# A change to a kernel

A Trainium2 kernel in Tile. Each change is traced through the code before it is run; then its result is given, and at the end why.

## The inputs

From the reference program:

~~~python
D_MODEL = 2048
BATCH = 1
SEQ = 1024
DEPTH = 1
DEC_BATCH = 1
DEC_SEQ = 32
PAST_LEN = 2048
CHUNK = 64
D_MIX = D_MODEL
W_GROUP = D_MIX // 4
W_A = W_GROUP
P_A = 64
H_A = W_A // P_A
N_A = 128
G_A = 2
K_A = 4
CONV_DIM_A = W_A + 2 * G_A * N_A
W_B = W_GROUP
D_B = 64
H_B = W_B // D_B
Q_BLOCK = 128
W_C = W_GROUP
H_C = 4
DH_C = W_C // H_C
K_C = 4
W_D = D_MIX - W_A - W_B - W_C
K_D = 31
SPLIT_SIZES = (W_A, CONV_DIM_A, H_A, W_B, W_B, W_B, W_B, W_C, W_C, H_C, H_C, W_D, W_D, W_D)
IN_COLS = sum(SPLIT_SIZES)
ALPHA = (2 * DEPTH) ** 0.25
BETA = (8 * DEPTH) ** -0.25
EPS = 1e-5
kernel_name = "hybrid_streaming_encoder_step"
~~~

The reference program's inputs, by name, type and shape:

~~~text
x_prompt: float32 [1, 1024, 2048]
x_sample: float32 [1, 32, 2048]
cache_k: float32 [1, 1, 2048, 8, 64]
cache_v: float32 [1, 1, 2048, 8, 64]
state_conv_a: float32 [1, 1, 3, 1024]
state_ssm: float32 [1, 1, 8, 64, 128]
state_conv_c: float32 [1, 1, 3, 512]
state_mlstm_c: float32 [1, 1, 4, 128, 128]
state_mlstm_n: float32 [1, 1, 4, 128]
state_mlstm_m: float32 [1, 1, 4]
state_conv_d: float32 [1, 1, 30, 512]
c_prompt: float32 [1, 2048]
c_sample: float32 [1, 2048]
w_mod: float32 [1, 2048, 6144]
b_mod: float32 [1, 6144]
w_in: float32 [1, 2048, 6160]
conv_a_w: float32 [1, 4, 1024]
conv_a_b: float32 [1, 1024]
dt_bias: float32 [1, 8]
a_log: float32 [1, 8]
d_skip: float32 [1, 8]
norm_a_w: float32 [1, 512]
conv_c_w: float32 [1, 4, 512]
conv_c_b: float32 [1, 512]
wq_c: float32 [1, 4, 128, 128]
wk_c: float32 [1, 4, 128, 128]
wv_c: float32 [1, 4, 128, 128]
ig_bias: float32 [1, 4]
fg_bias: float32 [1, 4]
norm_c_w: float32 [1, 512]
skip_c: float32 [1, 512]
conv_d_w: float32 [1, 31, 512]
conv_d_b: float32 [1, 512]
ln_d_g: float32 [1, 512]
ln_d_b: float32 [1, 512]
w_out: float32 [1, 2048, 2048]
ln_g: float32 [1, 2048]
ln_b: float32 [1, 2048]
~~~

## The kernel

This version passes the check below. Parts that the changes do not touch are left out, as marked.

~~~python
import concourse.bass as bass
import concourse.tile as tile
from concourse import mybir
from concourse._compat import with_exitstack
from concourse.masks import make_identity
F32 = mybir.dt.float32
F32R = mybir.dt.float32r
AF = mybir.ActivationFunctionType
ALU = mybir.AluOpType
PSUM = bass.MemoryType.PSUM
DRAM = bass.MemoryType.DRAM
P = 128
D = 2048
KD = D // P
SMP = 32
PAST = 2048
EPS = 1e-5
ALPHA = 2.0 ** 0.25
QSCALE = 0.125
KSCALE = 128.0 ** -0.5
CLAMP = 80.0
_CST = {}
# ... lines 23 to 31 left out
NCST = _n
T_ZA, T_XA, T_BA, T_CA = 0, 4, 8, 10
T_Q, T_K, T_V, T_G = 12, 16, 20, 24
T_XC, T_ZC = 28, 32
T_AD, T_BD, T_GD = 36, 40, 44
ORDER = (
# ... lines 38 to 47 left out
SLOT = 608
@with_exitstack
def step_kernel(ctx, tc, xp, xs, cst, wmss, wmg, bgate, win, wsm, wout, lng, lnb, ck, cv,
# ... lines 51 to 54 left out
    cp = ctx.enter_context(tc.tile_pool(name="cp", bufs=1))
    up = ctx.enter_context(tc.tile_pool(name="up", bufs=KD))
    wp = ctx.enter_context(tc.tile_pool(name="wp", bufs=3))
    io = ctx.enter_context(tc.tile_pool(name="io", bufs=20))
    wk = ctx.enter_context(tc.tile_pool(name="wk", bufs=13))
    sp = ctx.enter_context(tc.tile_pool(name="sp", bufs=2))
    dp = ctx.enter_context(tc.tile_pool(name="dp", bufs=1, space=DRAM))
    ps_ip = ctx.enter_context(tc.tile_pool(name="ps_ip", bufs=3, space=PSUM))
    ps_z = ctx.enter_context(tc.tile_pool(name="ps_z", bufs=2, space=PSUM))
    ps_s = ctx.enter_context(tc.tile_pool(name="ps_s", bufs=2, space=PSUM))
    ps_a = ctx.enter_context(tc.tile_pool(name="ps_a", bufs=1, space=PSUM))
    uid = [0]
    def nm(s):
        uid[0] += 1
        return f"{s}_{uid[0]}"
    def IO(s="io"):
        return io.tile([P, SLOT], F32, tag="io", name=nm(s))
    def WK(s="wk", shape=None):
        return wk.tile(shape or [P, SLOT], F32, tag="wk", name=nm(s))
    def ZT(s="z"):
        return ps_z.tile([P, 512], F32, tag="z", name=nm(s))
    def ST(s="s"):
        return ps_s.tile([P, 512], F32, tag="s", name=nm(s))
    def AT(s="a"):
        return ps_a.tile([P, 512], F32, tag="a", name=nm(s))
    def SM(w, s="sm", bufs=2, tag=None):
        return sp.tile([P, w], F32, tag=tag or f"sm_{s}", name=nm(s), bufs=bufs)
    def g4(ap, n):
        return ap.rearrange("p (a b) -> p a b", a=n)
    V = nc.vector
    A = nc.scalar
    G = nc.gpsimd
    T = nc.tensor
    cs = cp.tile([P, NCST], F32, name="cs")
    nc.sync.dma_start(cs, cst)
    def C(name, i=0, n=1):
        o, w = _CST[name]
        return cs[:, o + i:o + i + n]
    ident = cp.tile([P, P], F32, name="ident")
    make_identity(nc, ident)
    ones = cp.tile([P, P], F32, name="ones")
    G.memset(ones, 1.0)
    tri = cp.tile([P, P], F32, name="tri")
    G.affine_select(out=tri, in_=ones, pattern=[[1, P]], compare_op=ALU.is_ge, fill=0.0,
                    base=0, channel_multiplier=-1)
    eps = cp.tile([P, 1], F32, name="eps")
    G.memset(eps, EPS)
    mhalf = cp.tile([P, 1], F32, name="mhalf")
    G.memset(mhalf, -0.5)
    sel1 = cp.tile([P, 64], F32, name="sel1")
    sel2 = cp.tile([P, 64], F32, name="sel2")
    tmpsel = cp.tile([P, 64], F32, name="tmpsel")
    for sel, (s0, s1) in ((sel1, (0, 16)), (sel2, (32, 48))):
        G.affine_select(out=sel, in_=ones[:, :64], pattern=[[-1, 64]], compare_op=ALU.is_equal,
                        fill=0.0, base=-s0, channel_multiplier=1)
        G.affine_select(out=tmpsel, in_=ones[:, :64], pattern=[[-1, 64]], compare_op=ALU.is_equal,
                        fill=0.0, base=-s1, channel_multiplier=1)
        G.tensor_tensor(sel, sel, tmpsel, op=ALU.add)
    sgn = cp.tile([P, 1], F32, name="sgn")
    G.memset(sgn, 1.0)
    G.memset(sgn[32:64, :], -1.0)
    sbias = cp.tile([P, 1], F32, name="sbias")
    G.tensor_tensor(sbias, C("rb"), sgn, op=ALU.mult)
    mulc = cp.tile([P, 1], F32, name="mulc")
    A.activation(mulc, C("ral"), AF.Exp)
    V.tensor_scalar(mulc, mulc, -1.0, None, op0=ALU.mult)
    cT = g4(C("cT", 0, 32), KD)
    cpad = cp.tile([P, 2 * KD + 30], F32, name="cpad")
    V.memset(cpad[:, 2 * KD:], 0.0)
    V.tensor_copy(cpad[:, 0:2 * KD], C("cT", 0, 32))
    sel2c = cp.tile([P, 2], F32, name="sel2c")
    G.tensor_tensor(sel2c, ident[:, 0:2], ident[:, 32:34], op=ALU.add)
    G.tensor_tensor(sel2c, sel2c, ident[:, 64:66], op=ALU.add)
    G.tensor_tensor(sel2c, sel2c, ident[:, 96:98], op=ALU.add)
    mhi = cp.tile([6, 1], F32, name="mhi")
    mlo = cp.tile([6, 1], F32, name="mlo")
    G.affine_select(out=mhi, in_=ones[0:6, 0:1], pattern=[[0, 1]], compare_op=ALU.is_ge, fill=0.0,
                    base=2, channel_multiplier=-1)
    V.tensor_scalar(mlo, mhi, -1.0, 1.0, op0=ALU.mult, op1=ALU.add)
    sel64 = cp.tile([P, 64], F32, name="sel64")
    G.tensor_tensor(sel64, ident[:, 0:64], ident[:, 64:128], op=ALU.add)
    shiftH = cp.tile([P, KD, 2], F32R, name="shiftH")
    shiftL = cp.tile([P, KD, 2], F32R, name="shiftL")
    biasT = cp.tile([P, 49, 2], F32, name="biasT")
    scale1 = cp.tile([P, KD, 2], F32, name="scale1")
    ca_car = cp.tile([P, 8, 3], F32, name="ca_car")
    cc_car = cp.tile([P, 4, 3], F32, name="cc_car")
    cd_car = cp.tile([P, 4, 30], F32, name="cd_car")
    cas_o = cp.tile([P, 8, 3], F32, name="cas_o")
    ccs_o = cp.tile([P, 4, 3], F32, name="ccs_o")
    cds_o = cp.tile([P, 4, 30], F32, name="cds_o")
    hstate = [cp.tile([P, 256], F32, name=f"hst{g}") for g in range(2)]
    cnst = [cp.tile([P, 130], F32, name=f"cn{h}") for h in range(4)]
    mcar = cp.tile([64, 1], F32, name="mcar")
    ksc = dp.tile([4, P, 512], F32, name="ksc")
    vsc = dp.tile([4, P, 512], F32, name="vsc")
    ysc = [dp.tile([KD, P, 544], F32, name=f"ysc{h}") for h in range(2)]
    gsc = dp.tile([2, D], F32, name="gsc")
    usc = dp.tile([KD, P, 512], F32, name="usc")
    gpk = [dp.tile([4, P, 544], F32, name=f"gpk{h}") for h in range(2)]
    def behind(ins, other):
        if other is not None:
            tc.add_manual_dep(ins.ins, other.ins.name, mybir.DependencyInfo(
                mybir.DependencyClass.NoSync, mybir.DependencyReason.DATA), reason="order")
        return ins
    inorder = tc.keep_in_program_order
    begun = [None]
    def mod_sum(o, kq, ws):
        for i in (3, 0, 1, 2):
            c0 = 2 * (4 * kq + i)
            yield T.matmul(o[32 * i:32 * i + 32], cpad[:, c0:c0 + 32], ws[i][:, 0:512], start=(kq == 0),
                           stop=(kq == 3), skip_group_check=True)
    def mod_group(g, part):
        o = ZT("mod")
        for kq in range(4):
            ws = []
            for i in range(4):
                wr = IO("wmr")
                nc.sync.dma_start(wr[:, 0:512], wmss[g, 4 * kq + i, part])
                ws.append(wr)
                if i < 3:
                    yield 1
            with tc.high_priority():
                after = None
                for mm in mod_sum(o, kq, ws):
                    after = behind(mm, after)
            yield 1
        mod_columns(g, part, o, lambda i: i)
    def mod_columns(g, part, o, pin):
        pc = ST("modc")
        mr = WK("mr")
        V.tensor_copy(mr[:, 0:512], o)
        for j in range(4):
            pin(T.matmul(pc[:, 2 * j:2 * j + 2], mr[:, j * P:(j + 1) * P], sel2c, start=True, stop=True))
        ks = slice(4 * g, 4 * g + 4)
        if part == 1:
            V.scalar_tensor_tensor(scale1[:, ks, :], g4(pc[:, 0:8], 4), 1.0,
                                   C("bmod", 16 + 4 * g, 4).to_broadcast([P, 4, 2]), op0=ALU.add, op1=ALU.add)
        else:
            sh = SM(8, "shf")
            V.tensor_tensor(g4(sh, 4), g4(pc[:, 0:8], 4), C("bmod", 4 * g, 4).to_broadcast([P, 4, 2]), op=ALU.add)
            V.tensor_copy(shiftH[:, ks, :], g4(sh, 4))
            V.tensor_tensor(shiftL[:, ks, :], g4(sh, 4), shiftH[:, ks, :].bitcast(F32), op=ALU.subtract)
            for k in range(4 * g, 4 * g + 4):
                shift_columns(0, k)
    def load_norm(src, rows, keep):
        tiles = []
        for q in range(4):
            if keep and q < 3:
                t = up.tile([P, 546], F32, tag=("uh", "ul")[(len(keep) + q) % 2], name=nm("x"))
            else:
                t = (IO if keep else WK)("x")
            d = nc.sync.dma_start(t[:rows, 0:512], src[:, q * 512:(q + 1) * 512])
            if keep:
                inorder(d)
            tiles.append(t)
        st = SM(24, "bst", 3)
        for q in range(4):
            V.bn_stats(st[:rows, q * 6:(q + 1) * 6], tiles[q][:rows, 0:512])
        mv = SM(2, "bmv", 10)
        V.bn_aggr(mv[:rows], st[:rows])
        rs = SM(1, "brs", 10)
        A.activation(rs[:rows], mv[:rows, 1:2], AF.Sqrt, bias=eps[:rows])
        V.reciprocal(rs[:rows], rs[:rows])
        if keep:
            nb = SM(1, "bnb", 3)
            V.scalar_tensor_tensor(nb[:rows], mv[:rows, 0:1], -1.0, rs[:rows], op0=ALU.mult, op1=ALU.mult)
            for q in range(4):
                A.activation(tiles[q][:rows, 0:512], tiles[q][:rows, 0:512], AF.Identity, bias=nb[:rows],
                             scale=rs[:rows])
        return tiles, mv, rs
    U = {}
    def new_u(h, k):
        U[h, k] = (up.tile([P, 546], F32R, tag="uh", name=nm("uh")), up.tile([P, 546], F32R, tag="ul", name=nm("ul")))
        return U[h, k]
    def shift_columns(h, k):
        uh, ul = U[h, k]
        G.tensor_copy(uh[:, 0:2], shiftH[:, k, :].bitcast(F32))
        G.tensor_copy(ul[:, 0:2], shiftL[:, k, :].bitcast(F32))
    def build_u0(xts, k):
        uh, ul = new_u(0, k)
        uf = WK("uf")
        q, o = divmod(k, 4)
        pt = ST("xt")
        for t in range(4):
            inorder(T.transpose(pt[:, t * P:(t + 1) * P], xts[t][0][q][:, o * P:(o + 1) * P], ident))
        pt2 = AT("xt2")
        inorder(T.transpose(pt2[:, 0:SMP], xts[4][0][q][0:SMP, o * P:(o + 1) * P], ident[0:SMP, 0:SMP]))
        for pp, n, c0, j in ((pt, 512, 0, 0), (pt2, SMP, 512, 1)):
            A.activation(uf[:, c0:c0 + n], pp[:, 0:n], AF.Copy, scale=scale1[:, k, j:j + 1])
        V.tensor_copy(uh[:, 2:546], uf[:, 0:544])
        return (G.tensor_tensor(ul[:, 514:546], uf[:, 512:544], uh[:, 514:546].bitcast(F32), op=ALU.subtract),
                V.tensor_tensor(ul[:, 2:514], uf[:, 0:512], uh[:, 2:514].bitcast(F32), op=ALU.subtract))
    def prepare_u1(sts, k):
        xk = WK("xk")
        x4 = g4(xk[:, 0:512], 4)
        nc.sync.dma_start(x4, xp[512:, k * P:(k + 1) * P].rearrange("(t r) c -> r t c", r=P))
        for t in range(4):
            V.tensor_scalar(x4[:, t, :], x4[:, t, :], sts[t][1][:, 0:1], sts[t][2], op0=ALU.subtract, op1=ALU.mult)
        yield 1
        pt = ST("xt")
        for t in range(4):
            T.transpose(pt[:, t * P:(t + 1) * P], x4[:, t, :], ident)
        uf = WK("uf")
        A.activation(uf[:, 0:512], pt, AF.Copy, scale=scale1[:, k, 0:1])
        nc.sync.dma_start(usc[k], uf[:, 0:512])
    def build_u1(k):
        with tc.high_priority():
            uf = WK("uf")
            nc.sync.dma_start(uf[:, 0:512], usc[k])
            uh, ul = new_u(1, k)
            A.copy(uh[:, 2:514], uf[:, 0:512])
            V.tensor_tensor(ul[:, 2:514], uf[:, 0:512], uh[:, 2:514].bitcast(F32), op=ALU.subtract)
            shift_columns(1, k)
    def split_w(src, shape, pool=None):
        wr = wp.tile(shape, F32, tag="wr", name=nm("wr"), bufs=2)
        nc.sync.dma_start(wr, src)
        p, th, tl = (pool, "io", "io") if pool else (wp, "wh", "wl")
        wh = p.tile(shape, F32R, tag=th, name=nm("wh"))
        wl = p.tile(shape, F32R, tag=tl, name=nm("wl"))
        A.copy(wh, wr)
        V.tensor_tensor(wl, wr, wh.bitcast(F32), op=ALU.subtract)
        return wh, wl, wr
    def spans(h, shift):
        if h == 0:
            return ((0, 0, 2, 274), (274, 272, 0, 272)) if shift else ((2, 0, 0, 272), (274, 272, 0, 272))
        return ((0, 0, 2, 258), (258, 256, 0, 256)) if shift else ((2, 0, 0, 512),)
    def col_tile(h, tid, shift=None):
        if shift is None:
            shift = h == 0
        src = win[tid]
        with tc.high_priority():
            w = [split_w(src[:, q * 1024:(q + 1) * 1024].rearrange("p (a b) -> p a b", a=8), [P, 8, P])
                 for q in range(2)]
        res = []
        sp_ = spans(h, shift)
        for i, (c0, t0, o, n) in enumerate(sp_):
            pt = ps_ip.tile([P, 512], F32, tag="ip", name=nm("ip"))
            for k in range(KD):
                uh, ul = U[h, k]
                wh, wl, _ = w[k // 8]
                T.matmul(pt[:, 0:n], wh[:, k % 8, :], uh[:, c0:c0 + n], start=(k == 0), stop=False)
                T.matmul(pt[:, 0:n], wh[:, k % 8, :], ul[:, c0:c0 + n], start=False, stop=False)
                T.matmul(pt[:, 0:n], wl[:, k % 8, :], uh[:, c0:c0 + n], start=False, stop=(k == KD - 1))
                if (i, k) == ((0, KD - 1) if len(sp_) > 1 else (0, 7)):
                    yield 1
# ... lines 301 to 305 left out
    def evac(res, fn, tid, gap=0, base=0):
        with tc.high_priority():
            for pt, t0, n in res:
                m = min(n, 512 - t0)
                fn(base + t0, pt[:, 0:m], biasT[:, tid, 0:1])
                if n > m:
                    fn(base + 512 + gap, pt[:, m:n], biasT[:, tid, 1:2])
    def act_to(dst, func):
        def fn(o, p, b):
            A.activation(dst[:, o:o + p.shape[1]], p, func, bias=b)
        return fn
    def dve_to(dst):
        def fn(o, p, b):
            V.tensor_scalar(dst[:, o:o + p.shape[1]], p, b, None, op0=ALU.add)
        return fn
    R = {}
    def narrow(h):
        w = 544 if h == 0 else 512
        wb, hi = [], []
        with tc.high_priority():
            for q in range(2):
                wr = wp.tile([P, 8, P], F32, tag="wr", name=nm("wr"), bufs=2)
                nc.sync.dma_start(wr, wsm[:, q * 1024:(q + 1) * 1024].rearrange("p (a b) -> p a b", a=8))
                b_ = wp.tile([P, 8, P], F32R, tag="wh", name=nm("wb"))
                h_ = wp.tile([P, 8, P], F32R, tag="wl", name=nm("whi"))
                A.copy(b_, wr)
                V.tensor_copy(h_, wr)
                for c in (16, 48, 80):
                    V.tensor_tensor(b_[:, :, c:c + 8], wr[:, :, c:c + 8], h_[:, :, c:c + 8].bitcast(F32),
                                    op=ALU.subtract)
                    V.tensor_scalar(h_[:, :, c:c + 8], wr[:, :, c:c + 8], 0.0, None, op0=ALU.mult)
                wb.append(b_)
# ... lines 338 to 340 left out
        for c0, t0, o, n in spans(h, h == 0):
            pt = ps_ip.tile([P, 512], F32, tag="ip", name=nm("ipn"))
            for k in range(KD):
                uh, ul = U[h, k]
                T.matmul(pt[:, 0:n], wb[k // 8][:, k % 8, :], uh[:, c0:c0 + n], start=(k == 0), stop=False)
                T.matmul(pt[:, 0:n], hi[k // 8][:, k % 8, :], ul[:, c0:c0 + n], start=False, stop=(k == KD - 1))
            if o:
                V.tensor_copy(biasT[:, 48, :], pt[:, 0:o])
# ... lines 349 to 352 left out
        for c0, n in ((0, 512),) if h else ((0, 272), (272, 272)):
            p1 = ST("sel1")
            T.matmul(p1[0:64, 0:n], sel1, raw[:, c0:c0 + n], start=True, stop=True)
            A.activation(v[0:64, c0:c0 + n], p1[0:64, 0:n], AF.Identity, bias=sbias[0:64], scale=sgn[0:64])
            p2 = ST("sel2")
            T.matmul(p2[0:64, 0:n], sel2, raw[:, c0:c0 + n], start=True, stop=True)
            A.activation(irow[0:64, c0:c0 + n], p2[0:64, 0:n], AF.Identity, bias=C("rig")[0:64])
        r = slice(0, 64)
        e = WK("e")
# ... lines 362 to 366 left out
        A.activation(ln[r, 0:w], w1[r, 0:w], AF.Ln)
        V.scalar_tensor_tensor(w1[r, 0:w], w1[r, 0:w], -1.0, e[r, 0:w], op0=ALU.add, op1=ALU.subtract)
        V.tensor_tensor(ln[r, 0:w], ln[r, 0:w], w1[r, 0:w], op=ALU.subtract)
        V.scalar_tensor_tensor(v[r, 0:w], v[r, 0:w], 0.0, ln[r, 0:w], op0=ALU.max, op1=ALU.add)
        ad = e
        V.tensor_scalar(ad[r, 0:w], v[r, 0:w], mulc[r], None, op0=ALU.mult)
        acu = w1
        for c0 in range(0, w, P):
# ... lines 375 to 388 left out
        bm = sp.tile([64, 5, 130], F32, tag="bm", name=nm("bm"), bufs=1)
        for c in range(nch):
            c0 = c * P
            n = P if c < 4 else SMP
            V.tensor_tensor(bm[f, c, 0:n], acu[f, c0:c0 + n], m[f, c0:c0 + n], op=ALU.subtract)
            if c == 4:
                V.tensor_copy(bm[f, c, 128:129], C("rm0")[f])
# ... lines 396 to 401 left out
        if h == 0:
            V.memset(bm[f, 4, SMP:128], 0.0)
            V.tensor_copy(mprev0[f], m[f, 511:512])
        V.memset(bm[f, 0:nch, 129:130], 0.0)
        acd = dp.tile([8, 544], F32, name=f"acd{h}")
        bmd = dp.tile([4, nch, 130], F32, name=f"bmd{h}")
        nc.sync.dma_start(acd[:, 0:w], acu[0:8, 0:w])
        nc.sync.dma_start(bmd, bm[f, 0:nch, :])
        V.tensor_tensor(acu[f, 0:w], irow[f, 0:w], acu[f, 0:w], op=ALU.subtract)
        col = sp.tile([P, 5, 32], F32, tag="col", name=nm("col"), bufs=2)
        for c in range(nch):
            c0 = c * P
            n = P if c < 4 else SMP
            pc = ST("rt")
            T.transpose(pc[0:n, 0:64], acu[0:64, c0:c0 + n], ident[0:64, 0:64])
# ... lines 417 to 420 left out
            V.tensor_copy(col[0:n, c, 20:24], pc[0:n, 96:100])
            A.activation(col[0:n, c, 20:24], col[0:n, c, 20:24], AF.Exp, scale=-1.0)
        R[h] = (acd, bmd, col)
    mprev0 = cp.tile([64, 1], F32, name="mprev0")
    def conv_in(h, tap, car, st, j):
        t = IO("cin")
        if h == 0:
            V.memset(t[:, 0:tap - 1], 0.0)
            V.tensor_copy(t[:, tap - 1 + 512:2 * (tap - 1) + 512], st)
        else:
            V.tensor_copy(t[:, 0:tap - 1], car[:, j, :])
        return t
    def conv_run(h, t, tap, wname, j, bname):
        acc = IO("cv")
        n = 512 if h == 1 else 512 + tap - 1 + SMP
        V.tensor_scalar(acc[:, 0:n], t[:, 0:n], C(wname, j * tap), C(bname, j), op0=ALU.mult, op1=ALU.add)
        for i in range(1, tap):
            V.scalar_tensor_tensor(acc[:, 0:n], t[:, i:i + n], C(wname, j * tap + i), acc[:, 0:n],
                                   op0=ALU.mult, op1=ALU.add)
        return acc
    def conv_keep(h, t, tap, car, so, j):
        p = tap - 1
        G.tensor_copy(car[:, j, :], t[:, 512:512 + p])
        if h == 0:
            G.tensor_copy(so[:, j, :], t[:, 512 + p + SMP:512 + 2 * p + SMP])
    YA = {}
    def a_unit(h, g):
        tiles = {}
        for name, tid, j in (("B", T_BA + g, 4 + g), ("C", T_CA + g, 6 + g),
                             ("x0", T_XA + 2 * g, 2 * g), ("x1", T_XA + 2 * g + 1, 2 * g + 1)):
# ... lines 451 to 456 left out
            A.activation(acc[:, 0:n], acc[:, 0:n], AF.Silu)
            tiles[name] = acc
            yield 1
        zs = []
        for j in range(2):
            res = yield from col_tile(h, T_ZA + 2 * g + j)
            zt = IO("za")
            evac(res, act_to(zt, AF.Silu), T_ZA + 2 * g + j, gap=3)
            zs.append(zt)
            yield 1 + j
        acd, bmd, col = R[h]
        yg = [IO("yg") for _ in range(2)]
        if h == 0:
            for t in yg:
                V.memset(t[:, 512:515], 0.0)
        H = hstate[g]
        nch = 5 if h == 0 else 4
        def weights(c, n, cc):
# ... lines 475 to 479 left out
            wss = SM(4, "wss", 3)
            V.tensor_tensor(wss[0:n], bca[0:n, :, n - 1], col[0:n, c, 4 * g:4 * g + 4], op=ALU.subtract)
            A.activation(wss[0:n], wss[0:n], AF.Exp)
            px = ST("px")
            T.transpose(px[0:n, 0:128], tiles["x0"][:, cc], ident)
            T.transpose(px[0:n, 128:256], tiles["x1"][:, cc], ident)
            T.transpose(px[0:n, 256:384], tiles["B"][:, cc], ident)
            xd = WK("xd", [P, 2, 256])
            V.tensor_tensor(g4(xd[0:n, 0, :], 4), g4(px[0:n, 0:256], 4),
# ... lines 489 to 491 left out
            bt = sp.tile([P, P], F32, tag="bt", name=nm("bt"))
            A.copy(bt[0:n], px[0:n, 256:384])
            pg = ST("pg")
            T.matmul(pg[0:n, 0:n], tiles["B"][:, cc], tiles["C"][:, cc], start=True, stop=True)
            gt = sp.tile([P, P], F32, tag="gt", name=nm("gt"))
            V.tensor_tensor(gt[0:n, 0:n], pg[0:n, 0:n], tri[0:n, 0:n], op=ALU.mult)
            L = WK("L", [P, 4, P])
            for hh in range(4):
                V.tensor_scalar(L[0:n, hh, 0:n], bca[0:n, hh, 0:n], col[0:n, c, 4 * g + hh:4 * g + hh + 1], CLAMP,
                                op0=ALU.subtract, op1=ALU.min)
            A.activation(L[0:n, :, 0:n], L[0:n, :, 0:n], AF.Exp)
            G.tensor_tensor(L[0:n, :, 0:n], L[0:n, :, 0:n],
# ... lines 504 to 507 left out
            A.activation(ce[:, :, 0:n], bca[:, :, 0:n], AF.Exp)
            G.tensor_tensor(ce[:, :, 0:n], ce[:, :, 0:n], tiles["C"][:, None, cc].to_broadcast([P, 4, n]), op=ALU.mult)
            return L, xd, bt, el, ce
        def outputs(c, n, cc, L, xd, bt, el, ce):
            first = h == 0 and c == 0
            Hc = H
            if c == 4:
                Hc = sp.tile([P, 256], F32, tag="hs", name=nm("hs"), bufs=1)
# ... lines 516 to 528 left out
            for j in range(2):
                V.scalar_tensor_tensor(yg[j][:, cc], tiles[f"x{j}"][:, cc], C("dsk", 2 * g + j),
                                       py[:, j * P:j * P + n], op0=ALU.mult, op1=ALU.add)
            pst = ST("pst")
# ... lines 533 to 543 left out
        for c in range(nch + 1):
            done, todo = todo, None
            if c < nch:
                n = P if c < 4 else SMP
                c0 = c * P if c < 4 else 515
                cc = slice(c0, c0 + n)
# ... lines 550 to 558 left out
        YA[h, g] = yg
    def rsq(dst, src, scale):
        A.activation(dst, src, AF.Sqrt, bias=eps, scale=scale)
        V.reciprocal(dst, dst)
    def add4(tiles, n):
        s = WK("sum")
        G.tensor_tensor(s[:, 0:n], tiles[0][:, 0:n], tiles[1][:, 0:n], op=ALU.add)
        G.tensor_tensor(s[:, 0:n], s[:, 0:n], tiles[2][:, 0:n], op=ALU.add)
        G.tensor_tensor(s[:, 0:n], s[:, 0:n], tiles[3][:, 0:n], op=ALU.add)
        return s
    def sum_channels(s, n):
        out = []
        for c0 in range(0, n, 512):
            m = min(512, n - c0)
            pt = ST("sum")
            T.matmul(pt[:, 0:m], ones, s[:, c0:c0 + m], start=True, stop=True)
            out.append((pt, c0, m))
        return out
    def put_y(h, row, t, gap):
        nc.sync.dma_start(ysc[h][row, :, 0:512], t[:, 0:512])
        if h == 0:
            nc.sync.dma_start(ysc[h][row, :, 512:544], t[:, 512 + gap:544 + gap])
    def a_finish(h):
# ... lines 582 to 589 left out
        yield 1
        rs = WK("rs")
        for pt, c0, m in sum_channels(su, n):
            rsq(rs[:, c0:c0 + m], pt[:, 0:m], 1.0 / 512)
        yield 1
        for j, t in enumerate(ys):
            V.scalar_tensor_tensor(t[:, 0:n], t[:, 0:n], C("naw", j), rs[:, 0:n], op0=ALU.mult, op1=ALU.mult)
            put_y(h, j, t, 3)
    def stick(z, rows, nk, diag, carry):
        s = WK("s")
        kp = WK("kp")
        A.activation(s[0:rows, 0:nk], z, AF.Sigmoid, scale=QSCALE)
        A.activation(kp[0:rows, 0:nk], z, AF.Sigmoid, scale=-QSCALE)
        if diag is not None:
            diag(s, kp)
        pr = WK("pr")
        init = 1.0
        if carry is not None:
            A.copy(pr[0:rows, nk:nk + 1], carry[0:rows, 0:1])
            init = carry[0:rows, 0:1]
        V.tensor_tensor_scan(pr[0:rows, 0:nk][:, ::-1], kp[0:rows, 0:nk][:, ::-1], kp[0:rows, 0:nk][:, ::-1],
                             initial=init, op0=ALU.mult, op1=ALU.bypass)
        m = nk - 1 if carry is None else nk
        V.tensor_tensor(s[0:rows, 0:m], s[0:rows, 0:m], pr[0:rows, 1:m + 1], op=ALU.mult)
        return s, pr
    SQ = {}
    def parts(t, name, n=512):
        th = io.tile([P, 512], F32R, tag="io", name=nm(name + "h"))
        tl = io.tile([P, 512], F32R, tag="io", name=nm(name + "l"))
        A.copy(th, t[:, 0:n])
        V.tensor_tensor(tl, t[:, 0:n], th.bitcast(F32), op=ALU.subtract)
        return th, tl
    def products(out, x, y, start, stop):
        T.matmul(out, x[0], y[0], start=start, stop=False)
        T.matmul(out, x[0], y[1], start=False, stop=False)
        T.matmul(out, x[1], y[0], start=False, stop=stop)
    def b_gate(p):
        res = yield from col_tile(0, T_G + p, False)
        keep_gate(p, res)
        yield 2
    def keep_gate(p, res):
        t = WK("graw")
        with tc.high_priority():
            for pt, t0, n in res:
                A.copy(t[:, t0:t0 + n], pt)
        nc.sync.dma_start(gpk[0][p], t[:, 0:544])
    def b_unit(h, p):
        n = 544 if h == 0 else 512
        tt = {}
        for name, tid in (("q", T_Q + p), ("k", T_K + p), ("v", T_V + p)):
            res = yield from col_tile(h, tid)
            t = IO(name)
            evac(res, act_to(t, AF.Identity) if name == "q" else dve_to(t), tid)
            tt[name] = t
            yield 2 if (h, name) == (0, "v") else 1
# ... lines 645 to 661 left out
        if h == 0:
# ... lines 663 to 667 left out
            vs = sp.tile([SMP, P], F32, tag="vs", name=nm("vs"), bufs=4)
# ... lines 669 to 673 left out
            qb = sp.tile([P, SMP], F32, tag="qb", name=nm("qb"), bufs=2)
            G.tensor_copy(qb, q[:, 512:544])
            ks = sp.tile([P, SMP], F32, tag="ks", name=nm("ks"), bufs=4)
# ... lines 677 to 686 left out
            def diag(s, kp):
                b = slice(i * P, (i + 1) * P)
                G.affine_select(out=s[:, b], in_=s[:, b], pattern=[[-1, P]], compare_op=ALU.is_gt,
                                fill=0.0, base=0, channel_multiplier=1)
                G.affine_select(out=kp[:, b], in_=kp[:, b], pattern=[[-1, P]], compare_op=ALU.is_gt,
                                fill=1.0, base=0, channel_multiplier=1)
# ... lines 693 to 747 left out
    def b_sample(gq):
# ... lines 749 to 751 left out
        def diag(s, kp):
            for b in range(4):
                r = slice(32 * b, 32 * b + 32)
                G.affine_select(out=s[r, 0:SMP], in_=s[r, 0:SMP], pattern=[[-1, SMP]], compare_op=ALU.is_gt,
                                fill=0.0, base=0, channel_multiplier=1)
                G.affine_select(out=kp[r, 0:SMP], in_=kp[r, 0:SMP], pattern=[[-1, SMP]], compare_op=ALU.is_gt,
                                fill=1.0, base=0, channel_multiplier=1)
# ... lines 759 to 800 left out
        ys = sp.tile([P, 64], F32, tag="ysb", name=nm("ysb"), bufs=1)
        V.tensor_copy(ys, pa[:, 0:64])
        pt = ST("yst")
        T.transpose(pt[0:64, 0:P], ys, ident)
        yt = sp.tile([64, P], F32, tag="ysc", name=nm("ysc"), bufs=1)
# ... lines 806 to 809 left out
    def c_unit(h, hd):
# ... lines 811 to 844 left out
        if h == 0:
            v1s = sp.tile([SMP, 130], F32, tag="v1s", name=nm("v1s"), bufs=1)
            G.memset(v1s[:, 128:130], 1.0)
            pv2 = ST("pvc2")
            T.matmul(pv2[0:SMP, 0:P], xt[:, 518:550], wq[:, 2, :], start=True, stop=True)
            V.tensor_copy(v1s[:, 0:128], pv2[0:SMP, 0:P])
            bms = sp.tile([P, 1, 130], F32, tag="bms", name=nm("bms"), bufs=1)
            nc.sync.dma_start(bms, bmd[None, hd, 4:5, :].to_broadcast([P, 1, 130]))
            lists.append((4, 1, v1s, bms))
        hT = IO("hT")
        yield 1
        def back(hn, o, L):
            ph = ST("ph")
            T.transpose(ph[:, 0:L], hn[0:L], ident[0:L, 0:L])
            A.copy(hT[:, o:o + L], ph[:, 0:L])
        todo = None
        for cf, nn, v1t, bmt in lists:
            L = P if cf < 4 else SMP
# ... lines 863 to 867 left out
            W = WK("W", [P, 4, P])
# ... lines 869 to 876 left out
            for c in range(nn):
                A.activation(ge[:, c, 0:L], bmt[:, c, 0:L], AF.Exp, bias=bmt[:, c, 128:129])
            gl = SM(4, "gl", 2)
            V.tensor_copy(gl[:, 0:nn], ge[:, 0:nn, L - 1])
# ... lines 881 to 889 left out
            for c in range(nn):
                A.activation(ws[0:L, c:c + 1], col[0:L, cf + c, 8 + hd:9 + hd], AF.Exp, bias=bmt[0:L, c, L - 1:L])
            kw = WK("kw", [P, 4, P])
            for c in range(nn):
                V.tensor_scalar(kw[0:L, c, :], pk[0:L, c * P:(c + 1) * P], ws[0:L, c:c + 1], None, op0=ALU.mult)
            if cf == 4:
                CN = sp.tile([P, 130], F32, tag="cns", name=nm("cns"), bufs=1)
                nc.sync.dma_start(CN[:, 0:128], mcT[:, hd * P:(hd + 1) * P])
                V.tensor_copy(CN[:, 128:129], C("mn", hd))
            else:
                CN = cnst[hd]
            yield 1
            for c in range(nn):
# ... lines 903 to 929 left out
                hn = sp.tile([P, P], F32, tag="hn", name=nm("hn"))
                V.tensor_scalar(hn[0:L], pn[0:L, 0:128], mv[0:L, 0:1], dn[0:L, 1:2], op0=ALU.subtract, op1=ALU.mult)
                if todo:
                    back(*todo)
# ... lines 934 to 950 left out
    YD = {}
    def d_unit(h, j):
        res = yield from col_tile(h, T_BD + j)
        sb = IO("sb")
        evac(res, act_to(sb, AF.Sigmoid), T_BD + j, gap=30, base=30)
        yield 1
        res = yield from col_tile(h, T_AD + j)
        t = conv_in(h, 31, cd_car, C("std", 30 * j, 30), j)
        def mul(o, p, b):
            c = slice(o, o + p.shape[1])
            V.scalar_tensor_tensor(t[:, c], p, b, sb[:, c], op0=ALU.add, op1=ALU.mult)
        evac(res, mul, T_AD + j, gap=30, base=30)
        conv_keep(h, t, 31, cd_car, cds_o, j)
        yield 2
        acc = IO("cv")
        YD[h, j] = [acc]
        n = 512 if h == 1 else 574
# ... lines 968 to 973 left out
    def d_gate(h, j):
        res = yield from col_tile(h, T_GD + j)
        gd = IO("gd")
        evac(res, act_to(gd, AF.Silu), T_GD + j, gap=30)
        if h == 0:
            V.memset(gd[:, 512:542], 0.0)
        YD[h, j].append(gd)
        yield 2
    def d_finish(h):
# ... lines 983 to 987 left out
        for t, _ in tl:
# ... lines 989 to 992 left out
        for t, _ in tl:
# ... lines 994 to 997 left out
        yield 1
        rs = WK("rsd")
        for pt, c0, m in sum_channels(su, n):
            rsq(rs[:, c0:c0 + m], pt[:, 0:m], 1.0 / 512)
        yield 1
        for j, (t, gd) in enumerate(tl):
            V.tensor_tensor(t[:, 0:n], t[:, 0:n], rs[:, 0:n], op=ALU.mult)
            A.activation(t[:, 0:n], t[:, 0:n], AF.Silu, bias=C("ldb", j), scale=C("ldg", j))
            V.tensor_tensor(t[:, 0:n], t[:, 0:n], gd[:, 0:n], op=ALU.mult)
            put_y(h, 12 + j, t, 30)
# ... lines 1008 to 1028 left out
    Y, YS, OST, VAL = {}, {}, {}, {}
    def load_y(h, k):
# ... lines 1031 to 1033 left out
        if 4 <= k < 8:
            gf = WK("gf")
            nc.sync.dma_start(gf[:, 0:n], gpk[h][k - 4, :, 0:n])
            if h == 0:
                for j, c in enumerate((slice(0, 512), slice(512, 544))):
                    A.activation(gf[:, c], gf[:, c], AF.Silu, bias=biasT[:, T_G + k - 4, j:j + 1])
            V.tensor_tensor(yf[:, 0:n], yf[:, 0:n], gf[:, 0:n], op=ALU.mult)
        yh = up.tile([P, 546], F32R, tag="uh", name=nm("yh"))
        yl = up.tile([P, 546], F32R, tag="ul", name=nm("yl"))
        A.copy(yh[:, 0:n], yf[:, 0:n])
        V.tensor_tensor(yl[:, 0:n], yf[:, 0:n], yh[:, 0:n].bitcast(F32), op=ALU.subtract)
        if h == 0:
            if k == 0:
                YS[0] = io.tile([P, KD, SMP], F32, tag="io", name=nm("ys2"))
            G.tensor_copy(YS[0][:, k, :], yf[:, 512:544])
        Y[h, k] = (yh, yl)
    def row_norm(st, m):
        mv = sp.tile([P, 2], F32, tag="omv", name=nm("omv"), bufs=5)
        V.bn_aggr(mv[0:m], st[0:m])
        rs = sp.tile([P, 2], F32, tag="ors", name=nm("ors"), bufs=5)
        A.activation(rs[0:m, 0:1], mv[0:m, 1:2], AF.Sqrt, bias=eps[0:m])
        V.reciprocal(rs[0:m, 0:1], rs[0:m, 0:1])
        V.scalar_tensor_tensor(rs[0:m, 1:2], mv[0:m, 0:1], -1.0, rs[0:m, 0:1], op0=ALU.mult, op1=ALU.mult)
        return rs
    def out_proj(h):
        for t in range(5 if h == 0 else 4):
            OST[h, t] = sp.tile([P, 24], F32, tag="ost", name=nm("ost"), bufs=9)
        blocks = [(b * 512, 512) for b in range(4)] if h == 0 else [
            (0, 512), (512, 512), (1024, 512), (1536, 256), (1792, 256)]
        for c0, w in blocks:
# ... lines 1064 to 1071 left out
            acc = [ps_ip.tile([P, 512], F32, tag="ip", name=nm("op")) for _ in range(3)] + [ZT("op")]
            if h == 0:
                accs = AT("ops")
            def weights(k0, n, pool=None):
                src = wout[b, k0 // 4, :, :].rearrange("p (a b) -> p a b", a=4)[:, k0 % 4:k0 % 4 + n, o:o + w]
                with tc.high_priority():
                    wh, wl, wr = split_w(src, [P, n, w], pool)
                    if h == 0:
                        sample(k0, wr)
                return [(k0 + i, wh[:, i, :], wl[:, i, :]) for i in range(n)]
            def sample(k0, wr):
                after = None
                for i in range(4):
                    k, x = k0 + i // 2, i % 2
                    mm = T.matmul(accs[32 * i:32 * i + 32, 0:256], YS[0][:, k, :], wr[:, i // 2, x * 256:(x + 1) * 256],
                                  start=(k0 == 0), stop=(k0 == KD - 2), skip_group_check=True)
                    after = behind(mm, after)
            def product(t, ws, first, last):
                c = slice(t * P, (t + 1) * P)
                for i, (k, wh, wl) in enumerate(ws):
                    yh, yl = Y[h, k]
                    T.matmul(acc[t][:, 0:w], yh[:, c], wh, start=(first and i == 0), stop=False)
                    T.matmul(acc[t][:, 0:w], yh[:, c], wl, start=False, stop=False)
                    T.matmul(acc[t][:, 0:w], yl[:, c], wh, start=False, stop=(last and i == len(ws) - 1))
            def residual(t, m, xsrc, r0, oin, g):
                xt = WK("xr")
                nc.sync.dma_start(xt[0:m, 0:w], xsrc[r0:r0 + m, c0:c0 + w])
                if o == 0:
                    VAL[h, t, b] = (IO if b < 3 else WK)("val")
                vt = VAL[h, t, b]
                val = vt[0:m, o:o + w]
# ... lines 1103 to 1133 left out
            if h == 0:
                so = WK("so")
                A.copy(so[:, 0:256], accs[:, 0:256])
                pt = ST("pso")
                for x in range(2):
                    T.matmul(pt[0:SMP, x * 256:(x + 1) * 256], sel64[:, 32 * x:32 * x + 32], so[:, 0:256],
                             start=True, stop=True)
                residual(4, SMP, xs, 0, pt[0:SMP, :], gb[1])
    def finish0():
        groups = [(t, P, o_yp, t * P) for t in range(4)] + [(4, SMP, o_ys, 0)]
        rss = [row_norm(OST[0, t], m) for t, m, _, _ in groups]
        yield 1
        for b in range(4):
            lg, lb = WK("lg"), WK("lb")
            nc.sync.dma_start(lg[:, 0:512], lng[None, b * 512:(b + 1) * 512].to_broadcast([P, 512]))
            nc.sync.dma_start(lb[:, 0:512], lnb[None, b * 512:(b + 1) * 512].to_broadcast([P, 512]))
            for (t, m, osrc, r0), rs in zip(groups, rss):
                vt = WK("val2")
                val = vt[0:m, 0:512]
                nc.sync.dma_start(val, rsc[t * P:t * P + m, b * 512:(b + 1) * 512])
                A.activation(val, val, AF.Identity, bias=rs[0:m, 1:2], scale=rs[0:m, 0:1])
                V.tensor_tensor(val, val, lg[0:m, 0:512], op=ALU.mult)
                V.tensor_tensor(val, val, lb[0:m, 0:512], op=ALU.add)
                nc.sync.dma_start(osrc[r0:r0 + m, b * 512:(b + 1) * 512], val)
                yield 1
    GL = []
    def prepare1():
        for b in range(4):
# ... lines 1162 to 1167 left out
            hi = wk.tile([P, SLOT], F32R, tag="wk", name=nm("ghi"))
            A.copy(hi[0:6, 0:512], x[0:6, 0:512])
            V.tensor_tensor(x[0:6, 0:512], x[0:6, 0:512], hi[0:6, 0:512].bitcast(F32), op=ALU.subtract)
            V.tensor_scalar(x[0:6, 0:512], x[0:6, 0:512], mlo[0:6], None, op0=ALU.mult)
            V.scalar_tensor_tensor(hi[0:6, 0:512], hi[0:6, 0:512].bitcast(F32), mhi[0:6], x[0:6, 0:512],
                                   op0=ALU.mult, op1=ALU.add)
            GL.append(hi)
    def finish1(t):
        rs = row_norm(OST[1, t], P)
        m2 = sp.tile([P, 6], F32, tag="m2", name=nm("m2"), bufs=2)
        mh = sp.tile([P, 1], F32R, tag="mh", name=nm("mh"), bufs=2)
        G.memset(m2, 1.0)
        A.copy(mh, rs[:, 1:2])
        m23 = g4(m2, 2)
        V.tensor_copy(m23[:, :, 0], mh.bitcast(F32).to_broadcast([P, 2]))
        V.tensor_tensor(m23[:, :, 1], rs[:, 1:2].to_broadcast([P, 2]), mh.bitcast(F32).to_broadcast([P, 2]),
                        op=ALU.subtract)
        pt = ST("pm2")
        T.transpose(pt[0:6, 0:P], m2, ident)
        m2t = sp.tile([6, P], F32R, tag="m2t", name=nm("m2t"), bufs=2)
        A.copy(m2t, pt[0:6, 0:P])
        for b in range(4):
            pf = AT("pf") if b % 2 else ST("pf")
            T.matmul(pf, m2t, GL[b][0:6, 0:512], start=True, stop=True)
            val = VAL[1, t, b][:, 0:512]
            V.scalar_tensor_tensor(val, val, rs[:, 0:1], pf, op0=ALU.mult, op1=ALU.add)
            nc.sync.dma_start(o_yp[512 + t * P:512 + (t + 1) * P, b * 512:(b + 1) * 512], val)
    rsc = dp.tile([5 * P, D], F32, name="rsc")
    def startup():
        xts = [load_norm(xp[t * P:(t + 1) * P, :], P, "ab"[:1 + t % 2]) for t in range(4)]
        xts.append(load_norm(xs, SMP, "a"))
        w = [[], []]
        sp_ = spans(0, False)
        acc = [[ps_ip.tile([P, 512], F32, tag="ip", name=nm("ip")) for _ in range(2)],
               [ps_ip.tile([P, 512], F32, tag="ip", name=nm("ip")), ZT("ip")]]
        def load_weights(x, q):
            src = win[T_G + x][:, q * 1024:(q + 1) * 1024].rearrange("p (a b) -> p a b", a=8)
            wr = wp.tile([P, 8, P], F32, tag="wr", name=nm("wr"), bufs=2)
            inorder(nc.sync.dma_start(wr, src))
            if (x, q) != (1, 1):
                wh = wp.tile([P, 8, P], F32R, tag="wh", name=nm("wh"))
                wl = wp.tile([P, 8, P], F32R, tag="wl", name=nm("wl"))
                A.copy(wh, wr)
                V.tensor_tensor(wl, wr, wh.bitcast(F32), op=ALU.subtract)
                w[x].extend((wh[:, i, :], wl[:, i, :]) for i in range(8))
                return
            for c in range(2):
                wh = io.tile([P, 4, P], F32R, tag="io", name=nm("wh"))
                wl = io.tile([P, 4, P], F32R, tag="io", name=nm("wl"))
                A.copy(wh, wr[:, 4 * c:4 * c + 4, :])
                V.tensor_tensor(wl, wr[:, 4 * c:4 * c + 4, :], wh.bitcast(F32), op=ALU.subtract)
                w[x].extend((wh[:, i, :], wl[:, i, :]) for i in range(4))
        def quads(g):
            ws = []
            for kk in range(KD):
                wr = IO("wmr")
                begun[0] = inorder(nc.sync.dma_start(wr[:, 0:512], wmss[g, kk, 1]))
                ws.append(wr)
            if g < 2:
                load_weights(0, g)
                load_weights(1, g)
            o = ZT("mod")
            for kq in range(4):
                for mm in mod_sum(o, kq, ws[4 * kq:4 * kq + 4]):
                    inorder(mm)
                yield o
        def part(x, i, g):
            c0, t0, _, n = sp_[i]
            for k in range(4 * g, 4 * g + 4):
                uh, ul = U[0, k]
                wh, wl = w[x][k]
                o = acc[x][i][:, 0:n]
                inorder(T.matmul(o, wh, uh[:, c0:c0 + n], start=(k == 0), stop=False))
                inorder(T.matmul(o, wh, ul[:, c0:c0 + n], start=False, stop=False))
                inorder(T.matmul(o, wl, uh[:, c0:c0 + n], start=False, stop=(k == KD - 1)))
        def parts_of(g):
            for x in range(2):
                for i in range(2):
                    part(x, i, g)
                    yield 1
        m = quads(0)
        for _ in range(3):
            next(m)
        for g in range(4):
            o = next(m)
            m = quads(g + 1) if g < 3 else iter(())
            p = parts_of(g - 1) if g else iter(())
            next(p, None)
            mod_columns(g, 1, o, inorder)
            for i in range(4):
                if i < 3:
                    next(p, None)
                begun[1:] = build_u0(xts, 4 * g + i)
                if i < 3:
                    next(m, None)
        for _ in parts_of(3):
            pass
        for x in range(2):
            keep_gate(x, [(acc[x][i][:, 0:n], t0, n) for i, (_, t0, _, n) in enumerate(sp_)])
    startup()
    for i in begun:
        ctx.enter_context(tc.issue_after(i.ins))
    sts1 = []
    def small_states():
        nc.sync.dma_start(o_cas.rearrange("(j p) t -> p j t", p=P), cas_o)
        nc.sync.dma_start(o_ccs.rearrange("(j p) t -> p j t", p=P), ccs_o)
        nc.sync.dma_start(o_cds.rearrange("(j p) t -> p j t", p=P), cds_o)
    ticks = []
    def tick():
        while ticks:
            try:
                next(ticks[0])
                return
            except StopIteration:
                ticks.pop(0)
    def prep():
        todo = None
        for k in range(KD):
            g = prepare_u1(sts1, k)
            next(g)
            if todo:
                next(todo, None)
            todo = g
            yield 1
        next(todo, None)
    def stage1(g):
        for v in g:
            yield
            if v == 2:
                return
    def chain(*gs):
        for g in gs:
            yield from g
    def stage_n(g, n):
        for _ in range(n):
            yield next(g)
    def weave(mains, others, rate=2):
        total = sum(n for _, n in mains)
        done = 0
        at = [0] * len(others)
        for g, _ in mains:
            for _ in g:
# ... lines 1310 to 1312 left out
                for x, (o, n) in enumerate(others):
                    while at[x] * total < done * n:
                        at[x] += 1
                        next(o, None)
        for o, _ in others:
            for _ in o:
                pass
    prev = []
    for h in range(2):
        B = [b_unit(h, p) for p in range(4)]
# ... lines 1323 to 1336 left out
        for n, (mains, others) in enumerate(ORDER):
# ... lines 1338 to 1340 left out
            if n == 0:
                if h == 0:
                    sts1.extend(load_norm(xp[512 + t * P:512 + (t + 1) * P, :], P, "") for t in range(4))
                    ticks.append(prep())
                    ticks.extend(gate(b) for b in range(4))
                narrow(h)
        prev = [(chain(Au[1], a_finish(h)), 8 - h)]
# ... lines 1348 to 1361 left out
_OUTS = [
# ... lines 1363 to 1366 left out
def _layout(i):
# ... lines 1368 to 1370 left out
    taps = lambda a: a.T.reshape(-1, P, a.shape[0]).transpose(1, 0, 2).reshape(P, -1)
    def rows(parts):
        r = np.zeros((P, 1), np.float32)
        for r0, a in parts:
            r[r0:r0 + a.size, 0] = a.reshape(-1)
        return r
    c = np.stack([f("c_prompt")[0], f("c_sample")[0]])
    cst = np.concatenate([
# ... lines 1379 to 1383 left out
        f("state_mlstm_n")[0, 0].T, c.reshape(2, KD, P).transpose(2, 1, 0).reshape(P, 32),
        rows([(0, f("dt_bias")[0]), (32, f("fg_bias")[0])]), rows([(32, f("ig_bias")[0])]),
        rows([(0, f("a_log")[0])]), rows([(32, f("state_mlstm_m")[0, 0])]),
    ], axis=1)
    assert cst.shape == (P, NCST)
# ... lines 1389 to 1412 left out
def _unlayout(r):
    import numpy as np
    def group(y, k, v, ca, ssm, cc, mc, mn, mm, cd, L):
        return (
            k.T.reshape(1, 1, L, 8, 64), v.reshape(1, 1, L, 8, 64), ca.T.reshape(1, 1, 3, 1024),
            ssm.T.reshape(1, 1, 8, 64, 128), cc.T.reshape(1, 1, 3, 512),
            mc.reshape(P, 4, P).transpose(1, 2, 0).reshape(1, 1, 4, P, P), mn.T.reshape(1, 1, 4, P),
            mm.reshape(1, 1, 4), cd.T.reshape(1, 1, 30, 512),
        )
    out = (r[0].reshape(1, 1024, 2048), r[1].reshape(1, 32, 2048)) + group(None, *r[2:11], 1024) + group(
        None, *r[11:20], 32)
    return tuple(np.ascontiguousarray(a) for a in out)
def kernel(**inputs):
# ... lines 1426 to 1429 left out
    for name, a in _layout(inputs):
        arrays[f"in_{name}_dram"] = a
        args.append(nc.dram_tensor(f"in_{name}_dram", a.shape, mybir.dt.from_np(a.dtype), kind="ExternalInput").ap())
    for n, shape in enumerate(_OUTS):
        args.append(nc.dram_tensor(f"out_{n}_dram", shape, F32, kind="ExternalOutput").ap())
# ... lines 1435 to 1439 left out
~~~

## The check

Each version is built for the chip and then run in the instruction-level simulator with its race detector on. The run must end, and the outputs must be finite and agree with the reference within bounds. A version can fail by a data race, a semaphore race, a deadlock, NaN or inf, wrong values, a read of memory that it has not written, or a refusal by the build. The simulator fills memory that was never written with NaN and refuses most reads of bytes that still belong to an earlier tile. Tile gives a tile its slot at its first write; tiles of one tag take their slots in the order in which the code first writes them, while other ready work may be reordered; a deadlock over slots is found when the kernel is built. The race detector takes semaphore waits and drains, with what follows from them, as order. Queue order serves between TensorE's matmuls and transposes, except in the row-tile case below; on another engine it does not order a compute instruction's write after an earlier compute instruction's read, whatever the distance. It also counts as data races, when nothing orders them, two engines on one PSUM bank and 32-partition quadrant, reads included; two matmuls from different row tiles of one tiling mode into one bank and quadrant; and two Pool instructions in which different Q7 cores both read or both write the same 16 partitions, the cores being counted from each operand's start partition. A wait on an engine's compute instruction covers its earlier compute instructions. Most reads of SBUF or PSUM bytes last written under another tensor's name are refused, padding included.

## Change 1, to the kernel above

~~~diff
--- before.py
+++ after.py
@@ -158,7 +158,7 @@
                 mybir.DependencyClass.NoSync, mybir.DependencyReason.DATA), reason="order")
         return ins
     inorder = tc.keep_in_program_order
-    begun = [None]
+    begun = [None, None]
     def mod_sum(o, kq, ws):
         for i in (3, 0, 1, 2):
             c0 = 2 * (4 * kq + i)
@@ -220,8 +220,11 @@
             nb = SM(1, "bnb", 3)
             V.scalar_tensor_tensor(nb[:rows], mv[:rows, 0:1], -1.0, rs[:rows], op0=ALU.mult, op1=ALU.mult)
             for q in range(4):
-                A.activation(tiles[q][:rows, 0:512], tiles[q][:rows, 0:512], AF.Identity, bias=nb[:rows],
-                             scale=rs[:rows])
+                x = tiles[q][:rows, 0:512]
+                if q % 2:
+                    V.tensor_scalar(x, x, rs[:rows], nb[:rows], op0=ALU.mult, op1=ALU.add)
+                else:
+                    A.activation(x, x, AF.Identity, bias=nb[:rows], scale=rs[:rows])
         return tiles, mv, rs
     U = {}
     def new_u(h, k):
@@ -231,20 +234,28 @@
         uh, ul = U[h, k]
         G.tensor_copy(uh[:, 0:2], shiftH[:, k, :].bitcast(F32))
         G.tensor_copy(ul[:, 0:2], shiftL[:, k, :].bitcast(F32))
-    def build_u0(xts, k):
-        uh, ul = new_u(0, k)
-        uf = WK("uf")
+    def turn_x(xts, k):
         q, o = divmod(k, 4)
+        xT = up.tile([P, 546], F32, tag=("uh", "ul")[k % 2], name=nm("xT"))
         pt = ST("xt")
         for t in range(4):
             inorder(T.transpose(pt[:, t * P:(t + 1) * P], xts[t][0][q][:, o * P:(o + 1) * P], ident))
         pt2 = AT("xt2")
         inorder(T.transpose(pt2[:, 0:SMP], xts[4][0][q][0:SMP, o * P:(o + 1) * P], ident[0:SMP, 0:SMP]))
-        for pp, n, c0, j in ((pt, 512, 0, 0), (pt2, SMP, 512, 1)):
-            A.activation(uf[:, c0:c0 + n], pp[:, 0:n], AF.Copy, scale=scale1[:, k, j:j + 1])
-        V.tensor_copy(uh[:, 2:546], uf[:, 0:544])
-        return (G.tensor_tensor(ul[:, 514:546], uf[:, 512:544], uh[:, 514:546].bitcast(F32), op=ALU.subtract),
-                V.tensor_tensor(ul[:, 2:514], uf[:, 0:512], uh[:, 2:514].bitcast(F32), op=ALU.subtract))
+        if k % 2:
+            A.copy(xT[:, 0:512], pt)
+        else:
+            V.tensor_copy(xT[:, 0:512], pt)
+        V.tensor_copy(xT[:, 512:544], pt2[:, 0:SMP])
+        return xT
+    def build_u0(xT, k):
+        uh, ul = new_u(0, k)
+        for n, c0, j in ((512, 0, 0), (SMP, 512, 1)):
+            x, h = xT[:, c0:c0 + n], uh[:, 2 + c0:2 + c0 + n]
+            A.activation(h, x, AF.Copy, scale=scale1[:, k, j:j + 1])
+            ins = V.scalar_tensor_tensor(ul[:, 2 + c0:2 + c0 + n], x, scale1[:, k, j:j + 1], h.bitcast(F32),
+                                         op0=ALU.mult, op1=ALU.subtract)
+        return ins
     def prepare_u1(sts, k):
         xk = WK("xk")
         x4 = g4(xk[:, 0:512], 4)
@@ -1246,22 +1257,25 @@
                     part(x, i, g)
                     yield 1
         m = quads(0)
-        for _ in range(3):
-            next(m)
+        xT = []
+        for i in range(4):
+            o = next(m)
+            xT.extend(turn_x(xts, k) for k in range(4 * i, 4 * i + 4))
+        mod_columns(0, 1, o, inorder)
         for g in range(4):
-            o = next(m)
+            for k in range(4 * g, 4 * g + 4):
+                begun[1] = build_u0(xT[k], k)
             m = quads(g + 1) if g < 3 else iter(())
-            p = parts_of(g - 1) if g else iter(())
-            next(p, None)
-            mod_columns(g, 1, o, inorder)
-            for i in range(4):
-                if i < 3:
-                    next(p, None)
-                begun[1:] = build_u0(xts, 4 * g + i)
-                if i < 3:
-                    next(m, None)
-        for _ in parts_of(3):
-            pass
+            p = parts_of(g)
+            for i in range(3):
+                o = next(m, None)
+                if i < 2:
+                    next(p)
+            o = next(m, None)
+            next(p)
+            if g < 3:
+                mod_columns(g + 1, 1, o, inorder)
+            next(p)
         for x in range(2):
             keep_gate(x, [(acc[x][i][:, 0:n], t0, n) for i, (_, t0, _, n) in enumerate(sp_)])
     startup()
~~~

### Trace

1. The hunks, in order.
- Hunk 1: `begun` gets two entries; `begun[0]` is set in `quads`, `begun[1]` in the `g` loop.
- Hunk 2: `load_norm` normalises odd `q` tiles with `V.tensor_scalar` using pointer scalars `rs`, `nb`; even `q` stay on ScalarE.
- Hunk 3: new `turn_x` transposes into `pt` (tag "s") and `pt2` (tag "a") and copies them into `xT`, a [P, 546] tile of pool `up`, tag "uh" for even k, "ul" for odd k. `build_u0` reads `xT` and writes `uh[:, 2:546]`, `ul[:, 2:546]`; the `uf` tile is gone.
- Hunk 4: `startup` runs all 16 `turn_x` first, then per `g` four `build_u0`, `quads(g+1)`, `parts_of(g)`, `mod_columns(g+1, ...)`.

2. Hunks 1 and 2. `build_u0` returns one instruction and runs 16 times, so neither entry is `None` at `tc.issue_after(i.ins)`. The new op computes x·rs + nb, equal to Identity with `scale=rs`, `bias=nb`. Both scalars are fp32 [rows, 1] and start at partition 0 like `x`, so the dtype and quadrant conditions hold.

3. Values in hunk 3. `pt` is fully written by four transposes, `pt2[:, 0:32]` by one. `xT[:, 0:544]` is written, and `build_u0` reads exactly 0:512 and 512:544. For odd k ScalarE reads `pt` and VectorE reads `pt2`, tiles of different pools and so different banks. `ul` = x·scale − `uh`, the same hi/lo split. `part` reads columns 2:274 and 274:546 from `spans(0, False)`, all written. `A.copy(uh[:, 2:514], ...)` in `build_u1` already has ScalarE writing an F32R tile; the scaled Copy also takes a `scale`. `scale1` columns 4g..4g+3 come from `mod_columns(g, 1, ...)`, called before the builds of group g.

4. Generator counts. `quads` yields 4 times; it receives 3 + 1 `next` calls. `parts_of` yields 4 times; it receives 2 + 1 + 1. Every matmul is emitted and the last `o` follows `kq == 3`.

5. Slots of `up`, 16 per tag. In `load_norm` the tag index is `(len(keep) + q) % 2` for q < 3. With "a" (t = 0, 2, 4): ul, uh, ul. With "ab" (t = 1, 3): uh, ul, uh. So "uh" holds 3·1 + 2·2 = 7 tiles and "ul" 3·2 + 2·1 = 8. `xT` adds 8 to each. A q-tile is released after the transposes of k = 4q+3.
- "ul": 8 + xT1 + xT3 = 10; the q = 0 tiles of t = 0, 2, 4 leave, 7; xT5, xT7 give 9; the q = 1 tiles of t = 1, 3 leave, 7; xT9, xT11 give 9; three leave, 6; xT13, xT15 give 8.
- "uh" peaks at 9 and also ends with 8 `xT`.
- Builds: k = 0 gives uh 9, ul 9, then xT0 leaves (uh 8). k = 1: uh 9, ul 10, xT1 leaves (ul 9). Before `ul` of k is written the tag holds k U tiles plus the odd `xT` from k on. k = 13: 13 + 2 + new = 16, then xT13 leaves, 15. k = 14: the new `ul` makes 16 (U0..U14, xT15). "uh" at k = 14: U0..U13 = 14, xT14, new = 16; xT14 leaves, 15.
- k = 15: `uh` takes the last "uh" slot. `ul` needs a 17th "ul" slot: U0..U14 and xT15 fill all 16.

6. Can a "ul" slot free for k = 15? xT15 is read by `V.scalar_tensor_tensor(ul[...], x, ...)`, the instruction that first writes the new `ul`, and again by the `c0 = 512` pass, so it cannot leave first. The U[0, k] tiles are read by `part`, and later by every `col_tile(0, ...)` and `narrow(0)`, whose loops `for k in range(KD): uh, ul = U[h, k]` read U[0, 0] through U[0, 15] into one accumulator. U[0, 0]'s `ul` is also read by the second span's matmuls and by later column tiles. Its release depends on all accessors. In `narrow`, `hi[...] × ul` for k = 0 in span 2 needs weights and a "ip" slot; the three "ip" slots are held by `acc[0][0]`, `acc[0][1]`, `acc[1][0]` until `keep_gate` reads them, and that follows `part(x, i, 3)`, which reads U[0, 15]'s `ul`. `ps_ip` has `bufs=3`, so no later "ip" tile gets a slot before then. The cycle closes: `ul` of k = 15 waits for a slot, every U slot waits for later "ip" matmuls, those wait for `keep_gate`, which waits for `ul` of k = 15.

7. Cross-check with the version before. There the q = 3 tiles are `IO`, and the `up` x tiles are all gone after k = 11; at k = 15 each tag holds U0..U14 plus the new tile, exactly 16. The margin was zero, and `xT15` in "ul" is the one tile too many.

8. Other slot tags, for an earlier cycle. Tag "io", 20 slots: five q = 3 tiles plus 16 `wmr` is 21; the sixteenth `wmr` waits for the first `mod_sum` quad, which needs only `cpad` and four loads, so it frees. `load_weights(1, 1)` adds four "io" tiles in `quads(1)`, when the x tiles have left: 16 + 4 = 20. Tag "z", 2 slots: `acc[1][1]` is first written in `part(1, 1, 0)`; `o` of group g+1 is read by `mod_columns` before group g+2's is written, so at most two are live. Tags "wh"/"wl", 3 slots: (0,0), (1,0), (0,1), as the `(1, 1)` branch arranges. Tag "wr", 2 slots, frees after each split. None of these blocks.

9. Left out: parts of `col_tile`, `narrow`, `gate`, `weave` and the main loop. The printed `startup`, `new_u` and the printed matmul loops of `col_tile` and `narrow` decide the count.

10. Weighing. The values, operands and PSUM use of the new code close in steps 2 to 4. The "ul" count reaches 17 at `build_u0(xT[15], 15)` on every schedule, since one instruction reads xT15 and writes the new tile while fifteen U tiles cannot leave. A deadlock over slots is found at build, before any simulation. The forecast is a deadlock.

Verdict before the run: it deadlocks (chance of passing: 4 in 100).

### Result

The version deadlocked.

~~~text
DeadlockException: Deadlock detected!
Tile v1s_1044_6587 (needed by I-6588, InstMemset from kernel.py::858) is waiting for a slot of tag 'v1s' of pool 'sp' (bufs=1); all of that tag's slots are held by v1s_888_5625.
Tile m2_3390_19930 (needed by I-19932, InstMemset from kernel.py::1190) is waiting for a slot of tag 'm2' of pool 'sp' (bufs=2); all of that tag's slots are held by m2_3367_19752, m2_3378_19838.
Tile wr_263_1226 (needed by I-1227, InstDMACopy from kernel.py::282) is waiting for a slot of tag 'wr' of pool 'wp' (bufs=2); all of that tag's slots are held by wr_217_995, wr_220_1001.
Tile ip_223_1007 (needed by I-1008, InstMatmult from kernel.py::307) is waiting for a slot of tag 'ip' of pool 'ps_ip' (bufs=3); all of that tag's slots are held by ip_41_279, ip_42_280, ip_43_281.
Tile ul_214_934 (needed by I-936, InstTensorScalarPtr from kernel.py::256) is waiting for a slot of tag 'ul' of pool 'up' (bufs=16); all of that tag's slots are held by ul_119_513, ul_121_519, ul_123_525, ul_125_531, ul_154_658, ul_156_664, ul_158_670, ul_160_676, ul_181_787, ul_183_793, ul_185_799, ul_187_805, ul_208_916, ul_210_922, ul_212_928, xT_113_494.
Tile mod_246_1177 (needed by I-1186, InstMatmult from kernel.py::165) is waiting for a slot of tag 'z' of pool 'ps_z' (bufs=2); all of that tag's slots are held by ip_44_282, mod_224_1056.
Tile wmr_276_1311 (needed by I-1312, InstDMACopy from kernel.py::173) is waiting for a slot of tag 'io' of pool 'io' (bufs=20); all of that tag's slots are held by wh_148_580, wl_149_581, wmr_247_1178, wmr_248_1180, wmr_249_1182, wmr_250_1184, wmr_251_1190, wmr_252_1192, wmr_253_1194, wmr_254_1196, wmr_255_1202, wmr_256_1204, wmr_257_1206, wmr_258_1208, wmr_259_1214, wmr_260_1216, wmr_261_1218, wmr_262_1220, wmr_274_1307, wmr_275_1309.
Tile cns_1148_7195 (needed by I-7196, InstDMACopy from kernel.py::908) is waiting for a slot of tag 'cns' of pool 'sp' (bufs=1); all of that tag's slots are held by cns_993_6256.
[cut]
~~~

## Trying a fix

Steps 5 and 6 found this fault. The "ul" line shows it: ul_214_934 waits while fifteen U tiles and xT_113_494 hold all 16 slots. The cut message's other complaints follow. A repair must put xT15 elsewhere; tag "wk", with 13 slots, holds little else during `startup`.

~~~diff
--- before.py
+++ after.py
@@ -237,5 +237,8 @@
     def turn_x(xts, k):
         q, o = divmod(k, 4)
-        xT = up.tile([P, 546], F32, tag=("uh", "ul")[k % 2], name=nm("xT"))
+        if k == KD - 1:
+            xT = WK("xT")
+        else:
+            xT = up.tile([P, 546], F32, tag=("uh", "ul")[k % 2], name=nm("xT"))
         pt = ST("xt")
         for t in range(4):
~~~

At k = 15 "ul" now holds fifteen U tiles and the new one, exactly 16; "uh" reaches 16 at k = 14 and again at k = 15, after xT14 has left. In "wk", xT15 stands beside the `mr` tiles, far below 13, and its 608 columns hold the 544 used. No pool grows. The remaining risk is a race or refusal that the deadlock hid, since nothing was simulated; the passing version uses like operands, so a pass is likely. Chance of passing: 87 in 100.

The patched version passed the check.

The run confirms that moving `xT[15]` to "wk" cures the fault for the check, though nothing was run on a chip. Only the place of `xT[15]` changed, so the pass also bears out that the other complaints followed from it, though their chains run partly through left-out lines. The patch keeps every hunk and gives up one of the 13 "wk" slots until the k = 15 build. The "must" of the try is too strict: a seventeenth "ul" slot would be another place to mend, if space allows. No hunk was tested alone.

## Why change 1 failed

A tile keeps its slot until all its accesses are done, and an instruction that reads one tile of a tag while first writing another needs a slot for each. This follows from how Tile gives slots at the first write. Before the change the transposed data went through `uf` in pool `wk`, and no x tile of pool `up` outlived k = 11, so each tag ended exactly full.

On a chip. The build stops while the instructions are being ordered, so no program exists and nothing reaches a chip.

The trace in hindsight. Steps 5 and 6 decided it, and the message bears out both the slot count and the "ip" link.

The "ul" series of step 5 holds at k = 13 and k = 14, and so does its count for "uh". Step 8's "16 + 4 = 20" for "io" holds in program order.

Step 6 cited printed loops of the partly left-out `col_tile` and `narrow`. Steps 2 to 4 could not be tested by the deadlocked build; the patched version keeps the code that they judge, apart from the place of `xT[15]`, and it passed.

To carry over. When a change adds tiles to a tag or lets them live longer, count the live tiles of that tag at each first write, the last trip included, and compare with `bufs`. An instruction that reads a tile of a tag and first writes a new tile of that tag needs both slots at once.
